# A change to a kernel

A Trainium2 kernel in raw Bass for eight cores. Each change is traced through the code before it is run; then its result is given, and at the end why.

## The inputs

From the reference program:

~~~python
D_MODEL = 1024
BATCH = 8
SEQ = 4096
DEPTH = 1
HEAD_DIM = 64
DIL_GROUPS = ((128, 1), (512, 4), (2048, 16))
DIL_HEADS = 4
DIL_WIDTH = len(DIL_GROUPS) * DIL_HEADS * HEAD_DIM
DIL_OUT = DIL_HEADS * HEAD_DIM
SWA_Q_HEADS = 16
SWA_KV_HEADS = 2
SWA_REP = SWA_Q_HEADS // SWA_KV_HEADS
SWA_WINDOW = 128
SWA_Q_WIDTH = SWA_Q_HEADS * HEAD_DIM
SWA_KV_WIDTH = SWA_KV_HEADS * HEAD_DIM
N_ALIBI_HEADS = SWA_Q_HEADS + len(DIL_GROUPS) * DIL_HEADS
ATTN_BLOCK = 128
SPLIT_SIZES = (DIL_WIDTH, DIL_WIDTH, DIL_WIDTH, SWA_Q_WIDTH, SWA_KV_WIDTH, SWA_KV_WIDTH, D_MODEL, D_MODEL)
SPLIT_POINTS = tuple(sum(SPLIT_SIZES[:i + 1]) for i in range(len(SPLIT_SIZES) - 1))
IN_COLS = sum(SPLIT_SIZES)
N_EXPERTS = 32
TOP_K = 4
D_FF = 1024
SWIGLU_LIMIT = 7.0
SWIGLU_ALPHA = 1.702
MOE_BLOCK = 128
LN_EPS = 1e-5
DEEPNORM_ALPHA = (2 * DEPTH) ** 0.25
DEEPNORM_BETA = (8 * DEPTH) ** -0.25
NEG_INF = -1e30
def setup_inputs(seed: int = 0) -> dict:
    key = jax.random.key(seed)
    ks = jax.random.split(key, 20)
    f32 = jnp.float32
    beta = DEEPNORM_BETA
    col_scale = jnp.concatenate([
        jnp.ones((2 * DIL_WIDTH,), f32), jnp.full((DIL_WIDTH,), beta, f32),
        jnp.ones((SWA_Q_WIDTH + SWA_KV_WIDTH,), f32), jnp.full((SWA_KV_WIDTH,), beta, f32),
        jnp.ones((2 * D_MODEL,), f32)])
    nrm = lambda k, shape: jax.random.normal(k, shape, f32)
    return {
        "x": nrm(ks[0], (BATCH, SEQ, D_MODEL)),
        "w_in": nrm(ks[1], (DEPTH, D_MODEL, IN_COLS)) * (D_MODEL ** -0.5) * col_scale,
        "sinks": 0.5 * nrm(ks[2], (DEPTH, SWA_Q_HEADS)),
        "w_proj_a": nrm(ks[3], (DEPTH, DIL_OUT, D_MODEL)) * (DIL_OUT ** -0.5),
        "w_proj_b": nrm(ks[4], (DEPTH, SWA_Q_WIDTH, D_MODEL)) * (SWA_Q_WIDTH ** -0.5),
        "w_out": nrm(ks[5], (DEPTH, D_MODEL, D_MODEL)) * (D_MODEL ** -0.5) * beta,
        "ln1_g": 1.0 + 0.05 * nrm(ks[6], (DEPTH, D_MODEL)),
        "ln1_b": 0.02 * nrm(ks[7], (DEPTH, D_MODEL)),
        "router_w": nrm(ks[8], (DEPTH, D_MODEL, N_EXPERTS)) * (D_MODEL ** -0.5),
        "router_b": 0.01 * nrm(ks[9], (DEPTH, N_EXPERTS)),
        "w_gate": nrm(ks[10], (DEPTH, N_EXPERTS, D_MODEL, D_FF)) * (D_MODEL ** -0.5),
        "b_gate": 0.02 * nrm(ks[11], (DEPTH, N_EXPERTS, D_FF)),
        "w_up": nrm(ks[12], (DEPTH, N_EXPERTS, D_MODEL, D_FF)) * (D_MODEL ** -0.5),
        "b_up": 0.02 * nrm(ks[13], (DEPTH, N_EXPERTS, D_FF)),
        "w_down": nrm(ks[14], (DEPTH, N_EXPERTS, D_FF, D_MODEL)) * (D_FF ** -0.5) * beta,
        "b_down": 0.02 * nrm(ks[15], (DEPTH, N_EXPERTS, D_MODEL)),
        "ln2_g": 1.0 + 0.05 * nrm(ks[16], (DEPTH, D_MODEL)),
        "ln2_b": 0.02 * nrm(ks[17], (DEPTH, D_MODEL)),
    }
~~~

## The kernel

This version passes the check below. Parts that the changes do not touch are left out, as marked.

~~~python
import numpy as np
from contextlib import ExitStack
import concourse.bass as bass
import concourse.mybir as mybir
from concourse.bass_utils import run_bass_kernel_spmd
F32 = mybir.dt.float32
BF16 = mybir.dt.bfloat16
I32 = mybir.dt.int32
U32 = mybir.dt.uint32
AF = mybir.ActivationFunctionType
ALU = mybir.AluOpType
AX = mybir.AxisListType
S = 4096
D = 1024
NT = S // 128
NCORES = 8
ALPHA = 2.0 ** 0.25
LN_EPS = 1e-5
NEG = -1.0e30
NE = 32
CAP = 640
# ... lines 22 to 27 stand in the diff
MASKS = [(127, 1), (128, 1), (128, 4), (128, 16)]
DIL = [1, 1, 4, 16]
def host_consts():
    ident = np.eye(128, dtype=np.float32)
    nd = np.zeros((128, 4, 256), dtype=np.float32)
    k = np.arange(128)[:, None]
    q = np.arange(256)[None, :]
    for m, (maxd, scale) in enumerate(MASKS):
# ... lines 36 to 45 left out
GROUPS = []
# ... lines 47 to 58 left out
for _n in range(len(GROUPS)):
    _a, _v = TAKEN[-1] if TAKEN else (0, 0)
    TAKEN.append((_a + by_act(_n), _v + (not by_act(_n))))
# ... lines 62 to 72 left out
        self.sem, self.n = sem, 0
# ... lines 74 to 76 left out
def build():
    nc = bass.Bass("TRN2", target_bir_lowering=False)
    x = nc.dram_tensor("x", [S, D], F32, kind="ExternalInput").ap()
    w_in = nc.dram_tensor("w_in", [D, IN_COLS], F32, kind="ExternalInput").ap()
    ident_d = nc.dram_tensor("ident", [128, 128], F32, kind="ExternalInput").ap()
    negd_d = nc.dram_tensor("negd", [128, 1024], F32, kind="ExternalInput").ap()
    sinkc_d = nc.dram_tensor("sinkc", [128, 16], F32, kind="ExternalInput").ap()
    out = nc.dram_tensor("out", [S, D], F32, kind="ExternalOutput").ap()
    o_d = nc.dram_tensor("o_scratch", [S, 1280], BF16, kind="ExternalOutput").ap()
    nd_d = nc.dram_tensor("nd_scratch", [S, 780], F32, kind="ExternalOutput").ap()
    w_in_v = w_in.rearrange("(dc p) c -> p dc c", p=128)
    wpa_d = nc.dram_tensor("w_proj_a", [256, D], F32, kind="ExternalInput").ap()
    wpb_d = nc.dram_tensor("w_proj_b", [D, D], F32, kind="ExternalInput").ap()
    wo_d = nc.dram_tensor("w_out", [D, D], F32, kind="ExternalInput").ap()
    lnp_d = nc.dram_tensor("lnp", [128, 4 * D], F32, kind="ExternalInput").ap()
    rw_d = nc.dram_tensor("router_w", [D, 32], F32, kind="ExternalInput").ap()
    rb_d = nc.dram_tensor("rb", [128, 32], F32, kind="ExternalInput").ap()
    cst_d = nc.dram_tensor("cst", [128, 320], F32, kind="ExternalInput").ap()
    wgate_d = nc.dram_tensor("w_gate", [32, D, D], F32, kind="ExternalInput").ap()
    wup_d = nc.dram_tensor("w_up", [32, D, D], F32, kind="ExternalInput").ap()
    wdown_d = nc.dram_tensor("w_down", [32, D, D], F32, kind="ExternalInput").ap()
# ... lines 98 to 106 stand in the diff
        def sb(name, shape, dt, st=es):
            return st.enter_context(nc.sbuf_tensor("sb_" + name, shape, dt))
        def ps(name, shape, dt, st=es):
            return st.enter_context(nc.psum_tensor("ps_" + name, shape, dt))
        def sem(name):
            return es.enter_context(nc.semaphore(name))
        s_bar = sem("barrier")
        def barrier(e, k):
            e.drain().then_inc(s_bar, 1)
            e.wait_ge(s_bar, 5 * k)
        ident = sb("ident", [128, 128], F32)
# ... lines 118 to 124 stand in the diff
        OT0 = sb("OT0", [128, 5120], BF16)
        XM = sb("XM", [128, 36864], BF16)
        xm = XM[:].rearrange("p (c t) -> p c t", c=8)
        xT, mT = xm[:, :, 512:S + 512], xm[:, :, 0:S]
        v_own = Own(sem("v_own"))
        a_own = Own(sem("a_own"))
        p_own = Own(sem("p_own"))
        NU = 16 * NJ
        with ExitStack() as p1:
            negd = sb("negd", [128, 4, 256], F32, p1)
            QT = [sb("QT%d" % i, [128, S + 128], BF16, p1) for i in range(2)]
            KT = [sb("KT0", [128, S], BF16, p1), OT0]
            V = [sb("V%d" % i, [128, NT, 2, 65], BF16, p1) for i in range(2)]
# ... lines 138 to 147 left out
            with ExitStack() as p0:
                xb = [sb("xb%d" % i, [128, 4, D], BF16, p0) for i in range(2)]
# ... lines 150 to 171 left out
        def sp_1(e):
# ... lines 173 to 175 left out
            for u in range(NU):
# ... lines 177 to 189 left out
                elif g > 0:
                    i = nd - 1
                    r = DIL[g]
                    nbs = NT // r
# ... lines 194 to 202 left out
        def pool_1(e):
# ... lines 204 to 207 left out
            def weights_in(j):
# ... lines 209 to 215 left out
                else:
# ... lines 217 to 220 left out
                    elif j >= 5:
# ... lines 222 to 224 left out
            def bias_of(j):
# ... lines 226 to 228 left out
                for h in range(2):
                    for kb in range(2):
                        m = e.tensor_scalar(out=bias[j % 2][:, h, kb * 256:(kb + 1) * 256], in0=negd[:, g, :],
                                            scalar1=float(slopes_of(g, p)[h]), scalar2=None, op0=ALU.mult)
                m.then_inc(s1_bias, 1)
            def sums_in(i):
                pp, t = i // 8, i % 8
                if i == 0:
                    e.wait_ge(s0_tr, NT)
# ... lines 238 to 244 left out
            def combine(i):
# ... lines 246 to 256 left out
                p_own.mark(e.tensor_tensor(out=oc[i % 2][:], in0=b[:, :, 0, :, 0:64],
                                           in1=b[:, :, 0, :, 64:65].to_broadcast([128, 4, 2, 64]), op=ALU.mult))
                combined.append(p_own.n)
# ... lines 260 to 297 left out
        def pe_1(e):
# ... lines 299 to 308 left out
            def group(n):
                kind, j, tg = GROUPS[n]
# ... lines 311 to 317 left out
                if tg == 0:
                    if kind == "Q":
                        e.wait_ge(d_wq[j % 2], 16 * sum(2 if JOBS[x][0] == 0 else 1 for x in range(j % 2, j + 1, 2)))
                    elif kind in "kK":
# ... lines 322 to 324 left out
                if kind in "kQK":
                    w = wq[j % 2] if kind == "Q" else wk[d]
# ... lines 327 to 329 left out
                else:
                    r = 1 if j < 0 else DIL[JOBS[j][0]]
                    nbs = NT // r
# ... lines 333 to 352 left out
            def values(u):
                j, t = u // 16, u % 16
                g = JOBS[j][0]
                nbs = NT // DIL[g]
# ... lines 357 to 399 left out
        def place_of(n):
            kind, j, tg = GROUPS[n]
            r = 1 if j < 0 else DIL[JOBS[j][0]]
            d = int(j >= 0 and JOBS[j][0] > 0)
            if kind in "vV":
                return (V[d][:, tg * 4:(tg + 1) * 4, :, 0:64],
                        pj[n % 2][:].rearrange("p (k h c) -> p k h c", k=4, h=2))
            dst = QT[j % 2] if kind == "Q" else KT[d]
            if r == 1:
                return dst[:, tg * 512:(tg + 1) * 512], pj[n % 2][:]
            w = 512 // r
            return (dst[:, 0:S].rearrange("p (r m) -> p r m", r=r)[:, :, tg * w:(tg + 1) * w],
                    pj[n % 2][:].rearrange("p (m r) -> p r m", r=r))
        def act_1(e):
            def take(n):
                e.wait_ge(s1_pj, n + 1)
                dst, src = place_of(n)
                e.copy(out=dst, in_=src).then_inc(s1_pja, 1)
            def turned(tg):
                for k in (0, 2):
                    i = tg * 4 + k
                    e.wait_ge(s0_tr, i + 1)
                    e.copy(out=xT[:, :, i * 128:(i + 1) * 128], in_=pst[k][:].rearrange("p (c t) -> p c t", c=8)).then_inc(s0_ea, 1)
            def result(u):
# ... lines 424 to 427 left out
                e.copy(out=raw[(nd - 1) % 3][:], in_=pO[u % 2][:]).then_inc(s1_oa, 1)
            e.wait_ge(d_sink, 16)
            e.activation(out=esink[:], in_=esink[:], func=AF.Exp).then_inc(s1_esink, 1)
# ... lines 431 to 437 left out
            for u in range(NU + 2):
                if u < NU:
# ... lines 440 to 443 left out
                    e.activation(out=PT[u % 4][:, :, 0:w], in_=tmp[u % 2][:, :, 0:w], func=AF.Exp, scale=0.125).then_inc(s1_exp, 1)
# ... lines 445 to 449 left out
        def dve_1(e):
            def take(n):
                e.wait_ge(s1_pj, n + 1)
                dst, src = place_of(n)
                e.tensor_copy(out=dst, in_=src).then_inc(s1_pjv, 1)
# ... lines 455 to 459 left out
            def result(u):
# ... lines 461 to 465 left out
                v_own.mark(e.tensor_tensor(out=den[b][:], in0=pO[b][:, :, :, 64],
                                           in1=esink[:, p, :].unsqueeze(1).to_broadcast([128, 2, 2]), op=ALU.add))
                e.wait_ge(v_own.sem, v_own.n)
                v_own.mark(e.reciprocal(out=den[b][:], in_=den[b][:]))
# ... lines 470 to 472 left out
                e.tensor_tensor(out=ob[i % 2][:, t % 2 * 2:t % 2 * 2 + 2, :, :], in0=pO[b][:, :, :, 0:64],
                                in1=den[b][:].unsqueeze(3).to_broadcast([128, 2, 2, 64]), op=ALU.mult).then_inc(s1_ov, 1)
# ... lines 475 to 500 left out
        NSL = 8 * NT // 4
        pW = ExitStack()
        W = [W0] + [sb("W%d" % i, [128, 8192], BF16, es if i < 3 else pW) for i in range(1, 5)]
        def quarter(q, kind):
            n = 3 * q + kind
            w, m = (0, n) if n < 3 else (1 + (n - 3) // 4, (n - 3) % 4)
            return W[w][:, m * 2048:(m + 1) * 2048].rearrange("p (c f) -> p c f", c=8)
        wga, wgb, wpb = [[quarter(q, kind) for q in range(4)] for kind in range(3)]
        wpa = W0[:, 6144:8192].rearrange("p (c f) -> p c f", c=2)
        wo = W[4][:].rearrange("p (c f) -> p c f", c=8)
        oT = [OT0[:].rearrange("p (c t) -> p c t", c=10), W[3][:, 2048:7168].rearrange("p (c t) -> p c t", c=10)]
        NYB = 3
        with ExitStack() as p2:
# ... lines 514 to 523 stand in the diff
            nhalf = sb("nhalf", [128, 1], F32, p2)
            lg = sb("lg", [128, 32], F32, p2)
            top8 = sb("top8", [128, 8], F32, p2)
            idx8 = sb("idx8", [128, 8], U32, p2)
            idxf = [sb("idxf%d" % i, [128, 4], F32, p2) for i in range(2)]
            mask = sb("mask", [128, 32], F32, p2)
            slotf = sb("slotf", [128, 32], F32, p2)
            ovf = sb("ovf", [128, 32], F32, p2)
            lim = sb("lim", [128, 32], F32, p2)
            CNT = sb("CNT", [128, 32], F32, p2)
            oh = sb("oh", [128, 4, 4, 32], F32, p2)
            j4 = sb("j4", [128, 4, 32], F32, p2)
            gd = sb("gd", [128, 4, 32], F32, p2)
            gts = oh[0:32, :, :, :].rearrange("p t k x -> p (t k x)")
            slotk = sb("slotk", [128, 4, 4], F32, p2)
# ... lines 539 to 544 stand in the diff
        d_oT = [sem("d_oT%d" % i) for i in range(2)]
# ... lines 546 to 562 stand in the diff
            return t // 2 if t >= 0 and t % 2 == 0 and t // 2 < NT else None
        def group_at(s, first):
            k = s - first
            return k // 8 if k >= 0 and k % 8 == 0 and k // 8 < 8 else None
        def quarter_in(e, q):
            e.dma_start(out=wga[q], in_=w_in_v[:, :, C_GA + q * 256:C_GA + (q + 1) * 256]).then_inc(d_w2[q], 16)
            e.dma_start(out=wgb[q], in_=w_in_v[:, :, C_GB + q * 256:C_GB + (q + 1) * 256]).then_inc(d_w2[q], 16)
            for h in range(2):
# ... lines 571 to 590 left out
        def sp_2(e):
            def x_in2(T):
                if T >= 4:
                    e.wait_ge(d_y32[T % 4], 16 * (T // 4))
                    e.wait_ge(s2_rt, 2 * (T - 3))
                    e.wait_ge(s2_yb, T - 3)
                e.dma_start(out=xz[T % 4][:], in_=x[T * 128:(T + 1) * 128, :]).then_inc(d_x2[T % 4], 16)
            attn_in(e, 1)
            for s in range(NSLOTS):
# ... lines 600 to 602 left out
                T = tile_at(s, Y_AT)
                if T is not None:
                    e.wait_ge(s2_y, T + 1)
                    e.dma_start(out=y32_d[T * 128:(T + 1) * 128, :], in_=xz[T % 4][:]).then_inc(d_y32[T % 4], 16)
                T = tile_at(s, 5)
                if T is not None:
                    x_in2(T)
                k = group_at(s, GT_AT)
                if k is not None:
                    e.wait_ge(s2_gts, k + 1)
                    e.dma_start(out=gT_d[:, k * 512:(k + 1) * 512], in_=gts).then_inc(d_gts, 16)
            for i in range(4):
                e.wait_ge(d_y32[i], 16 * 8)
            e.wait_ge(d_gts, 16 * 8)
        def pe_2(e):
            def front(s):
# ... lines 619 to 623 left out
                for bank, done, free, w_ in ((GA, s2_ga, s2_sa, wga[q]), (GB, s2_gb, s2_sb, wgb[q])):
                    if s >= 1:
                        e.wait_ge(free, s)
                    for dc in range(8):
                        m = e.matmul(out=bank[:], lhsT=w_[:, dc, qs], rhs=xT[:, dc, ts],
                                     start=(dc == 0), stop=(dc == 7))
                    m.then_inc(done, 1)
# ... lines 631 to 633 left out
                for bank, done, free, w_, c0, n in ((PA, s2_pa, s2_ma, wpa[:, :, d * 128:(d + 1) * 128], 8, 2),
                                                    (PB, s2_pb, s2_mb, wpb[q][:, :, qs], 0, 8)):
                    if s >= 1:
                        e.wait_ge(free, s)
                    for c in range(n):
                        m = e.matmul(out=bank[:], lhsT=w_[:, c, :], rhs=oT[g % 2][:, c0 + c, :],
                                     start=(c == 0), stop=(c == n - 1))
                    m.then_inc(done, 1)
            def output(t):
# ... lines 643 to 645 left out
                if t % 8 == 0:
                    e.wait_ge(s2_add, 8 * (T // 4 + 1))
                if t >= 2:
                    e.wait_ge(s2_z, t - 1)
                for dc in range(8):
                    m = e.matmul(out=(Z0, Z1)[hf][:], lhsT=mT[:, dc, T * 128:(T + 1) * 128], rhs=wo[:, dc, hf * 512:(hf + 1) * 512],
                                 start=(dc == 0), stop=(dc == 7))
                m.then_inc(s2_o, 1)
            def router_tr(t):
                T, hf = t // 2, t % 2
                if hf == 0:
                    e.wait_ge(s2_y, T + 1)
                if t >= 1:
                    e.wait_ge(s2_yTe, t)
                k = group_at(t + Y_AT, GT_AT)
                if k is not None:
                    e.wait_ge(s2_gts, k + 1)
                for c4 in range(4):
                    c = hf * 4 + c4
                    m = e.transpose(out=TB[:, c4 * 128:(c4 + 1) * 128], in_=xz[T % 4][:, c * 128:(c + 1) * 128], identity=ident[:])
                m.then_inc(s2_rt, 1)
            def logits(T):
                e.wait_ge(s2_yTe, 2 * T + 2)
                if T > OWN_CL:
                    e.wait_ge(s2_mask, T)
                elif T >= 1:
                    e.wait_ge(s2_clr, T)
# ... lines 673 to 675 left out
            def pos(T):
                bank = CL
                if T >= OWN_CL:
                    bank = GA
                    e.wait_ge(s2_sa, NSL)
                    e.wait_ge(s2_clr, T)
                e.wait_ge(s2_mask, T + 1)
# ... lines 683 to 689 stand in the diff
                m.then_inc(s2_gt, 1)
            for s in range(NSLOTS):
                if s == Y_AT:
                    e.wait_ge(d_c2, 16 * 4)
                k = group_at(s, GT_AT)
                if k is not None:
                    gates_tr(k)
                if s < NSL:
                    front(s)
                if 0 <= s - 8 < 2 * NT:
                    output(s - 8)
                T = tile_at(s, LOGITS_AT)
                if T is not None:
                    logits(T)
                if 0 <= s - Y_AT < 2 * NT:
                    router_tr(s - Y_AT)
                T = tile_at(s, POS_AT)
                if T is not None:
                    pos(T)
        def act_2(e):
            for s in range(NSLOTS):
                k = group_at(s, GT_AT)
                if k is not None:
                    e.wait_ge(s2_gt, k + 1)
                    if k >= 1:
# ... lines 715 to 725 stand in the diff
                    e.wait_ge(s2_rt, t + 1)
                    if T >= 1 and hf == 0:
                        e.wait_ge(s2_lg, T)
                    e.copy(out=yT[:, hf * 4:(hf + 1) * 4, :], in_=TB[:].rearrange("p (c t) -> p c t", c=4)).then_inc(s2_yTe, 1)
                T = tile_at(s, CAST_AT)
# ... lines 731 to 741 stand in the diff
                e.wait_ge(v_own.sem, v_own.n)
            def normed(T):
                e.wait_ge(s2_rs, T + 1)
                e.scalar_tensor_tensor(out=xz[T % 4][:], in0=xz[T % 4][:], scalar=mv[T % 2][:, 3:4], in1=ln1[:, 1, :],
                                       op0=ALU.mult, op1=ALU.add).then_inc(s2_y, 1)
            def choose(T):
                e.wait_ge(s2_lg, T + 1)
                own(e.tensor_tensor(out=lg[:], in0=CL[:, 0:32], in1=rb[:], op=ALU.add))
                own(e.max(out=top8[:], in_=lg[:]))
# ... lines 751 to 759 stand in the diff
                e.tensor_tensor(out=slotf[:], in0=bank[:, 32:64], in1=CNT[:], op=ALU.add)
                own(e.tensor_tensor(out=CNT[:], in0=bank[:, 64:96], in1=CNT[:], op=ALU.add))
                e.tensor_tensor(out=ovf[:], in0=slotf[:], in1=lim[:], op=ALU.is_ge).then_inc(s2_clr, 1)
            def place(T):
                if T >= 4 and T % 4 == 0:
                    e.wait_ge(d_gts, 16 * (T // 4))
                e.wait_ge(s2_clr, T + 1)
                own(e.scalar_tensor_tensor(out=slotf[:], in0=ovf[:], scalar=1.0e6, in1=slotf[:], op0=ALU.mult, op1=ALU.add))
                own(e.tensor_tensor(out=oh[:, T % 4, :, :], in0=iota_e.unsqueeze(1).to_broadcast([128, 4, 32]),
                                    in1=idxf[T % 2][:].unsqueeze(2).to_broadcast([128, 4, 32]), op=ALU.is_equal))
                own(e.tensor_tensor(out=j4[:], in0=oh[:, T % 4, :, :], in1=slotf[:].unsqueeze(1).to_broadcast([128, 4, 32]), op=ALU.mult))
# ... lines 771 to 789 stand in the diff
                if hf == 0:
                    e.wait_ge(d_x2[T % 4], 16 * (T // 4 + 1))
                e.wait_ge(s2_o, t + 1)
                e.scalar_tensor_tensor(out=xz[T % 4][:, hs], in0=xz[T % 4][:, hs], scalar=float(ALPHA), in1=(Z0, Z1)[hf][:],
                                       op0=ALU.mult, op1=ALU.add).then_inc(s2_z, 1)
            def norm(T):
                z, m = xz[T % 4], mv[T % 2]
                e.wait_ge(s2_z, 2 * T + 2)
                e.bn_stats(out=stats[:, 0:6], in_=z[:, 0:512])
                own(e.bn_stats(out=stats[:, 6:12], in_=z[:, 512:1024]))
                own(e.bn_aggr(out=m[:, 0:2], in_=stats[:, 0:12]))
                e.tensor_scalar(out=m[:, 2:3], in0=m[:, 1:2], scalar1=LN_EPS, scalar2=None, op0=ALU.add).then_inc(s2_var, 1)
                own(e.scalar_tensor_tensor(out=z[:], in0=z[:], scalar=m[:, 0:1], in1=ln1[:, 0, :],
                                           op0=ALU.subtract, op1=ALU.mult))
            for s in range(NSLOTS):
                if s == 8:
                    e.wait_ge(d_c2, 16 * 4)
                    e.tensor_copy(out=CNT[:], in_=ebase)
                    own(e.tensor_scalar(out=lim[:], in0=ebase, scalar1=float(CAP), scalar2=None, op0=ALU.add))
                Tp = tile_at(s, PLACE_AT)
                if Tp is not None:
                    positions(Tp)
                T = tile_at(s, POS_AT)
                if T is not None:
                    choose(T)
# ... lines 815 to 821 stand in the diff
                if s < NSL:
                    e.wait_ge(s2_pb, s + 1)
                    e.wait_ge(s2_sb, s + 1)
                    e.tensor_tensor(out=sb_[:], in0=PB[:], in1=sb_[:], op=ALU.mult).then_inc(s2_mb, 1)
                t = s - 8
                if 0 <= t < 2 * NT:
                    residual(t)
                    if t % 2 == 1:
# ... lines 830 to 851 stand in the diff
                    e.wait_ge(s2_var, T + 1)
                    e.tensor_tensor(out=mv[T % 2][:, 3:4], in0=mv[T % 2][:, 2:3], in1=nhalf[:], op=ALU.pow).then_inc(s2_rs, 1)
# ... lines 854 to 873 stand in the diff
                        load(e, 0, wgt, wgate_d, d_wg, 0)
                    elif s == NSL - 4:
                        load(e, 0, wup, wup_d, d_wu, 0)
                    elif s == NSL - 2:
# ... lines 878 to 890 stand in the diff
            zrow = sb("zrow", [128, D], BF16, p4)
            gsl = [sb("gsl%d" % i, [128, NB], F32, p4) for i in range(3)]
            gtt = [sb("gtt%d" % i, [128, SG], F32, p4) for i in range(2)]
            sgm = [sb("sgm%d" % i, [128, SG], F32, p4) for i in range(2)]
            ubt = [sb("ubt%d" % i, [128, SG], F32, p4) for i in range(2)]
            ysb = [sb("ysb%d" % i, [128, D], BF16, p4) for i in range(4)]
            pT = [ps("pT%d" % i, [128, 1024], BF16, p4) for i in range(2)]
# ... lines 898 to 900 left out
        wgt, wup, wdn = ([W[i][:].rearrange("p (c f) -> p c f", c=8) for i in two] for two in ((0, 3), (1, 5), (2, 4)))
        xsT = [XM[:, i * 5120:(i + 1) * 5120].rearrange("p (c t) -> p c t", c=8) for i in range(2)]
        xs = [XM[:, i * 5120:(i + 1) * 5120].rearrange("p (n d) -> p n d", n=NB) for i in (2, 3)]
# ... lines 904 to 906 left out
        d_xs = [sem("d_xs%d" % i) for i in range(2)]
        d_xsT = [sem("d_xsT%d" % i) for i in range(2)]
# ... lines 909 to 917 left out
        yrA = [W[i][:].bitcast(F32).rearrange("p (n d) -> p n d", n=4) for i in range(3)]
        NYA = 4 * len(yrA)
        TURN_AT = (2, 7, 12)
        NTB = len(TURN_AT)
        TB0 = NTB * 128
        def load(e, e_, dst, src, d, hf):
            e.dma_start(out=dst[e_ % 2][:, hf * 4:(hf + 1) * 4, :],
                        in_=src[e_].rearrange("(dc p) f -> p dc f", p=128)[:, hf * 4:(hf + 1) * 4, :]).then_inc(d[e_ % 2], 16)
        def load2(e, e_, dst, src, d):
            load(e, e_, dst, src, d, 0)
            load(e, e_, dst, src, d, 1)
        def sp_3(e):
            e.dma_start(out=bgu[:], in_=bgu_d).then_inc(d_bgu, 16)
            def rows_in(e_):
# ... lines 932 to 948 stand in the diff
            columns_in(1)
            e.wait_ge(s3_zr, 1)
            e.dma_start(out=ys_d[NSLOT:NSLOT + 128, :], in_=zrow[:]).then_inc(d_zrow, 16)
            for e_ in range(NE):
                if 1 <= e_ < NE - 1:
                    columns_in(e_ + 1)
# ... lines 955 to 961 stand in the diff
                    column_in(e_ + 2)
                if e_ == 2:
                    e.dma_start(out=ln2.rearrange("p a d -> p (a d)"), in_=lnp_d[:, 2048:4096]).then_inc(d_ln2, 16)
                c = e_ - 2
                if 0 <= c < 10:
                    if c >= 1:
                        e.wait_ge(s3_split, c)
# ... lines 969 to 971 left out
                if e_ == NE - 1:
                    e.wait_ge(s3_U, (NE - 1) * 16)
                    e.wait_ge(s3_Y, (NE - 1) * NB * 2)
                    for i, dst in enumerate(yrA):
                        e.dma_start(out=dst, in_=y32_d[i * 512:(i + 1) * 512, :].rearrange("(n p) d -> p n d", p=128)).then_inc(d_yrA, 16)
# ... lines 977 to 980 left out
            for i in range(4):
                e.wait_ge(d_ys[i], 16 * (NE * NB // 4))
            e.wait_ge(d_zrow, 16)
        def pe_3(e):
            def turn(e_, blk):
                n = e_ * NTB + blk
                if blk == 0:
                    e.wait_ge(d_xs[e_ % 2], 16 * (e_ // 2 + 1))
                if n >= 2:
                    e.wait_ge(s3_Te, n - 1)
                for dc in range(8):
                    m = e.transpose(out=pT[n % 2][:, dc * 128:(dc + 1) * 128],
                                    in_=xs[e_ % 2][:, blk, dc * 128:(dc + 1) * 128], identity=identb[:])
                m.then_inc(s3_T, 1)
            for blk in range(NTB):
                turn(0, blk)
            for e_ in range(NE):
                par = e_ % 2
                e.wait_ge(s3_Te, (e_ + 1) * NTB)
                e.wait_ge(d_xsT[par], 16 * (e_ // 2 + 1))
                e.wait_ge(d_wg[par], 32 * (e_ // 2 + 1))
                for n in range(16):
# ... lines 1003 to 1006 left out
                    for dc in range(8):
                        m = e.matmul(out=pG[n % 2][:, 0:SG], lhsT=wgt[par][:, dc, fc * 128:(fc + 1) * 128],
                                     rhs=xsT[par][:, dc, ss], start=(dc == 0), stop=(dc == 7))
# ... lines 1010 to 1014 left out
                    for dc in range(8):
                        m = e.matmul(out=pU[n % 2][:, 0:SG], lhsT=wup[par][:, dc, fc * 128:(fc + 1) * 128],
                                     rhs=xsT[par][:, dc, ss], start=(dc == 0), stop=(dc == 7))
                    m.then_inc(s3_U, 1)
                    if n in TURN_AT and e_ + 1 < NE:
# ... lines 1020 to 1031 left out
        def act_3(e):
            def turned(e_, blk):
                n = e_ * NTB + blk
# ... lines 1035 to 1037 left out
                e.copy(out=xsT[e_ % 2][:, :, blk * 128:(blk + 1) * 128],
                       in_=pT[n % 2][:].rearrange("p (c t) -> p c t", c=8)).then_inc(s3_Te, 1)
            for blk in range(NTB):
                turned(0, blk)
            for e_ in range(NE):
                for n in range(16):
# ... lines 1044 to 1047 left out
                    e.activation(out=sgm[n % 2][:], in_=gtt[n % 2][:], func=AF.Sigmoid, scale=1.702).then_inc(s3_sg, 1)
                    if n in TURN_AT and e_ + 1 < NE:
                        turned(e_ + 1, TURN_AT.index(n))
                e.wait_ge(d_gsl[e_ % 3], 16 * (e_ // 3 + 1))
                for blk in range(NB):
# ... lines 1053 to 1055 left out
                    for hf in range(2):
                        e.wait_ge(s3_Y, 2 * n + 1 + hf)
                        e.activation(out=ysb[n % 4][:, hf * 512:(hf + 1) * 512], in_=pY[hf][:], func=AF.Copy,
                                     scale=gsl[e_ % 3][:, blk:blk + 1]).then_inc(s3_ya, 1)
        def dve_3(e):
            def product(q):
# ... lines 1062 to 1067 left out
                e.scalar_tensor_tensor(out=hT[:, fc, sgi * SG:(sgi + 1) * SG], in0=ubt[q % 2][:], scalar=-6.0,
                                       in1=gtt[q % 2][:], op0=ALU.max, op1=ALU.mult).then_inc(s3_h, 1)
            def own(inst):
                v_own.mark(inst)
                e.wait_ge(v_own.sem, v_own.n)
            def split(c):
                e.wait_ge(d_whole, 48 * (c + 1))
                if c < 2:
                    p1, p2 = B1[:, c * 512:(c + 1) * 512], B2[:, c * 512:(c + 1) * 512]
                    own(e.tensor_copy(out=p2, in_=whole))
                    e.tensor_copy(out=p1[0:32, :], in_=p2[0:32, :])
                    own(e.tensor_tensor(out=rest, in0=whole, in1=p2, op=ALU.subtract))
                    e.tensor_copy(out=p1[32:64, :], in_=rest[32:64, :])
                    own(e.tensor_copy(out=p1[64:96, :], in_=rest[64:96, :]))
                    e.tensor_copy(out=p2[32:64, :], in_=p1[32:64, :])
                    e.tensor_tensor(out=p1[64:96, :], in0=rest[64:96, :], in1=p1[64:96, :], op=ALU.subtract).then_inc(s3_split, 1)
                else:
                    p1, p2 = G1[:, (c - 2) * 512:(c - 1) * 512], G2[:, (c - 2) * 512:(c - 1) * 512]
                    own(e.tensor_copy(out=p1, in_=whole))
                    own(e.tensor_tensor(out=rest, in0=whole, in1=p1, op=ALU.subtract))
                    own(e.tensor_copy(out=p2, in_=rest))
                    e.tensor_tensor(out=p2[64:96, :], in0=rest[64:96, :], in1=p2[64:96, :], op=ALU.subtract).then_inc(s3_split, 1)
# ... lines 1090 to 1094 left out
            for e_ in range(NE):
# ... lines 1096 to 1111 left out
        def pool_3(e):
# ... lines 1113 to 1116 left out
            for e_ in range(NE):
                for n in range(16):
                    q = e_ * 16 + n
                    e.wait_ge(s3_sg, q + 1)
                    e.tensor_tensor(out=gtt[n % 2][:], in0=gtt[n % 2][:], in1=sgm[n % 2][:], op=ALU.mult).then_inc(s3_gs, 1)
                    if n == 2 and 1 <= e_ < NE - 1:
                        e.wait_ge(s3_Y, e_ * NB * 2)
                        load2(e, e_ + 1, wdn, wdown_d, d_wd)
                if e_ + 2 < NE:
# ... lines 1126 to 1129 left out
        NG, NYR, NOT = 6, 6, 4
        with ExitStack() as p5:
            yr = [sb("yr%d" % i, [128, D], F32, p5) for i in range(NYR)]
            z2 = [sb("z2_%d" % i, [128, D], F32, p5) for i in range(2)]
            tn = sb("tn", [128, D], F32, p5)
            ot = [sb("ot%d" % i, [128, D], F32, p5) for i in range(NOT)]
# ... lines 1136 to 1148 left out
        s4_sum, s4_z, s4_var, s4_sq, s4_o = (sem("s4_" + n) for n in ("sum", "z", "var", "sqrt", "o"))
        def sp_4(e):
# ... lines 1151 to 1154 left out
            for i in range(NT + 2):
                if NYA + NYR <= i + 3 < NT:
# ... lines 1157 to 1162 left out
            for i in range(NOT):
                e.wait_ge(d_out[i], 16 * (NT // NOT))
        def pool_4(e):
            bz = e.alloc_register("bz")
            e.reg_mov(bz, NSLOT)
            for i in range(NT):
                if i >= NG:
                    e.wait_ge(s4_sum, i - NG + 1)
                for k in range(4):
                    e.indirect_dma_start(
                        out=G[i % NG][:, k, :], out_offset=None, in_=ys_d[:, :],
                        in_offset=bass.IndirectOffsetOnAxis(ap=idx_all[:, i * 4 + k:i * 4 + k + 1], axis=0),
                        bounds_check=bz, oob_is_err=False).then_inc(d_G[i % NG], 16)
        def pe_4(e):
            e.wait_ge(s3_split, 10)
            for i in range(NT):
                if i >= 2:
                    e.wait_ge(s4_z, i - 1)
                for hf in range(2):
                    for tab, b in ((G1, B1), (G2, B2)):
                        e.matmul(out=pZ[i % 2][:, hf * 512:(hf + 1) * 512], lhsT=tab[:, i * 128:(i + 1) * 128],
                                 rhs=b[:, hf * 512:(hf + 1) * 512], start=(tab is G1), stop=False)
# ... lines 1185 to 1190 left out
        def dve_4(e):
            def own(inst):
                v_own.mark(inst)
                e.wait_ge(v_own.sem, v_own.n)
            def finish(i):
# ... lines 1196 to 1199 left out
                e.reciprocal(out=mv[:, 2:3], in_=mv[:, 3:4])
                own(e.scalar_tensor_tensor(out=tn[:], in0=z2[i % 2][:], scalar=mv[:, 0:1], in1=ln2[:, 0, :],
                                           op0=ALU.subtract, op1=ALU.mult))
                if i >= NOT:
                    e.wait_ge(d_out[i % NOT], 16 * (i // NOT))
                e.scalar_tensor_tensor(out=ot[i % NOT][:], in0=tn[:], scalar=mv[:, 2:3], in1=ln2[:, 1, :],
                                       op0=ALU.mult, op1=ALU.add).then_inc(s4_o, 1)
            e.wait_ge(d_ln2, 16)
            for i in range(NT):
# ... lines 1209 to 1214 left out
                e.scalar_tensor_tensor(out=z2[i % 2][:], in0=y_of(i), scalar=float(ALPHA), in1=pZ[i % 2][:],
                                       op0=ALU.mult, op1=ALU.add).then_inc(s4_z, 1)
                e.wait_ge(s4_z, i + 1)
                e.bn_stats(out=stats2[:, 0:6], in_=z2[i % 2][:, 0:512])
                own(e.bn_stats(out=stats2[:, 6:12], in_=z2[i % 2][:, 512:1024]))
                own(e.bn_aggr(out=mv[:, 0:2], in_=stats2[:, 0:12]))
# ... lines 1221 to 1223 left out
            finish(NT - 1)
        def act_4(e):
            for i in range(NT):
# ... lines 1227 to 1249 left out
            barrier(e, 2)
            dve_3(e)
            barrier(e, 3)
            dve_4(e)
        def gpsimd(e):
            pool_1(e)
            barrier(e, 1)
# ... lines 1257 to 1263 stand in the diff
        def sync(e):
            sp_1(e)
            barrier(e, 1)
            sp_2w(e)
            sp_2(e)
            barrier(e, 2)
            sp_3(e)
# ... lines 1271 to 1280 left out
def kernel(**inputs):
    if not _NC:
        _NC.append(build())
# ... lines 1284 to 1289 left out
    lnp = np.concatenate([np.broadcast_to(f(k)[None, :], (128, D)) for k in ("ln1_g", "ln1_b", "ln2_g", "ln2_b")], axis=1)
    rb = np.broadcast_to(f("router_b")[None, :], (128, 32))
    bgu = np.concatenate([f("b_gate").reshape(32, 8, 128).transpose(2, 0, 1).reshape(128, 256),
                          f("b_up").reshape(32, 8, 128).transpose(2, 0, 1).reshape(128, 256)], axis=1)
# ... lines 1294 to 1297 left out
    cst[:, 288:320] = (np.arange(32, dtype=np.float32) * CAP)[None, :]
# ... lines 1299 to 1304 left out
    for c in range(NCORES):
        m = dict(shared)
        m["x"] = x[c]
        in_maps.append(m)
    res = run_bass_kernel_spmd(nc, in_maps, core_ids=list(range(NCORES)))
    return np.stack([np.asarray(r["out"]) for r in res.results], axis=0)
~~~

## The check

Each version is built for the chip and then run in the instruction-level simulator with its race detector on. The run must end, and the outputs must be finite and agree with the reference within bounds. A version can fail by a data race, a semaphore race, a deadlock, NaN or inf, wrong values, a read of memory that it has not written, or a refusal by the build. The simulator fills memory that was never written with NaN and refuses most reads of bytes that still belong to an earlier tile.

## Change 1, to the kernel above

~~~diff
--- before.py
+++ after.py
@@ -22,6 +22,7 @@
 NB = CAP // 128
 SG = CAP // 2
 NSLOT = NE * CAP
+ROW = D + 2 * NE
 IN_COLS = 5632
 C_AQ, C_AK, C_AV, C_BQ, C_BK, C_BV, C_GA, C_GB = 0, 768, 1536, 2304, 3328, 3456, 3584, 4608
 SLOPES = [2.0 ** (-8.0 * (h + 1) / 28.0) for h in range(28)]
@@ -98,9 +99,8 @@
     bgu_d = nc.dram_tensor("bgu", [128, 512], F32, kind="ExternalInput").ap()
     bdn_d = nc.dram_tensor("b_down", [32, D], F32, kind="ExternalInput").ap()
     y32_d = nc.dram_tensor("y32_scratch", [S, D], F32, kind="ExternalOutput").ap()
-    xs_d = nc.dram_tensor("xs_scratch", [NSLOT, D], BF16, kind="ExternalOutput").ap()
+    xs_d = nc.dram_tensor("xs_scratch", [NSLOT, ROW], BF16, kind="ExternalOutput").ap()
     ys_d = nc.dram_tensor("ys_scratch", [NSLOT + 128, D], BF16, kind="ExternalOutput").ap()
-    gs_d = nc.dram_tensor("gs_scratch", [NSLOT, 1], F32, kind="ExternalOutput").ap()
     gT_d = nc.dram_tensor("gT_scratch", [32, S], F32, kind="ExternalOutput").ap()
     es = ExitStack()
     with es:
@@ -118,7 +118,6 @@
         identb = sb("identb", [128, 128], BF16)
         esink = sb("esink", [128, 8, 2], F32)
         idx_all = sb("idx_all", [128, NT * 4], I32)
-        gate_all = sb("gate_all", [128, NT * 4], F32)
         cst = sb("cst", [128, 320], F32)
         utri, ones_f, iota_e, ebase = cst[:, 0:128], cst[:, 128:256], cst[:, 256:288], cst[:, 288:320]
         W0 = sb("W0", [128, 8192], BF16)
@@ -514,10 +513,10 @@
             rw = sb("rw", [128, 8, 32], F32, p2)
             rb = sb("rb", [128, 32], F32, p2)
             ln1 = sb("ln1", [128, 2, 1024], F32, p2)
-            sa = sb("sa", [128, 512], F32, p2)
+            sa = W[3][:, 7168:8192].bitcast(F32)
             sb_ = sb("sb", [128, 512], F32, p2)
             xz = [sb("xz%d" % i, [128, D], F32, p2) for i in range(4)]
-            ybf = [W[3][:, 7168:8192]] + [sb("ybf%d" % i, [128, D], BF16, p2)[:] for i in range(1, NYB)]
+            ybf = [sb("ybf%d" % i, [128, ROW], BF16, p2) for i in range(NYB)]
             yT = sb("yT", [128, 8, 128], F32, p2)
             stats = sb("stats", [128, 12], F32, p2)
             mv = [sb("mv%d" % i, [128, 4], F32, p2) for i in range(2)]
@@ -539,6 +538,7 @@
             okk = sb("okk", [128, 4, 4], F32, p2)
             e16 = sb("e16", [128, 4, 4], F32, p2)
             s4 = sb("s4", [128, 4], F32, p2)
+            ga = sb("ga", [128, 4, 4], F32, p2)
             GA, GB, PA, PB, Z0, Z1, TB, CL = [ps("B%d" % i, [128, 512], F32, p2) for i in range(8)]
         d_c2, d_wpa, d_wo2 = sem("d_c2"), sem("d_wpa"), sem("d_wo2")
         d_w2 = [sem("d_w2_%d" % i) for i in range(4)]
@@ -546,17 +546,16 @@
         d_x2 = [sem("d_x2_%d" % i) for i in range(4)]
         d_y32 = [sem("d_y32_%d" % i) for i in range(4)]
         d_xs2 = [sem("d_xs2_%d" % i) for i in range(NYB)]
-        d_gs2, d_gts = sem("d_gs2"), sem("d_gts")
+        d_gts = sem("d_gts")
         s2_ga, s2_gb, s2_pa, s2_pb, s2_o, s2_rt, s2_lg, s2_ps, s2_gt = (sem("s2_" + n) for n in (
             "ga", "gb", "pa", "pb", "o", "rt", "lg", "ps", "gt"))
         s2_sa, s2_sb, s2_yTe, s2_yb, s2_e, s2_gts = (sem("s2_" + n) for n in ("sa", "sb", "yTe", "yb", "e", "gts"))
-        s2_ma, s2_mb, s2_z, s2_var, s2_y, s2_mask, s2_dif, s2_clr, s2_idx, s2_gate, s2_gd = (sem("s2_" + n) for n in (
-            "ma", "mb", "z", "var", "y", "mask", "dif", "clr", "idx", "gate", "gd"))
-        s2_add, s2_rs = sem("s2_add"), sem("s2_rs")
+        s2_ma, s2_mb, s2_z, s2_var, s2_y, s2_mask, s2_dif, s2_clr, s2_idx, s2_gd = (sem("s2_" + n) for n in (
+            "ma", "mb", "z", "var", "y", "mask", "dif", "clr", "idx", "gd"))
+        s2_add, s2_rs, s2_tail = sem("s2_add"), sem("s2_rs"), sem("s2_tail")
         Y_AT, LOGITS_AT, CAST_AT, POS_AT, PLACE_AT = 10, 12, 12, 13, 14
-        EXP_AT, GATE_AT, GT_AT = 19, 20, 21
+        EXP_AT, GT_AT = 13, 21
         NSLOTS = NSL + 15
-        SENT, LATE = 4 * NT - 16, 12
         OWN_CL = (NSL - POS_AT + 1) // 2
         def tile_at(s, first):
             t = s - first
@@ -683,7 +682,7 @@
                 e.matmul(out=bank[:, 32:64], lhsT=utri, rhs=mask[:], start=True, stop=True)
                 e.matmul(out=bank[:, 64:96], lhsT=ones_f, rhs=mask[:], start=True, stop=True).then_inc(s2_ps, 1)
             def gates_tr(k):
-                e.wait_ge(s2_gd, k + 1)
+                e.wait_ge(s2_gd, 4 * k + 4)
                 e.wait_ge(s2_yTe, min(8 * k + GT_AT - Y_AT, 2 * NT))
                 for t in range(4):
                     m = e.transpose(out=TB[0:32, t * 128:(t + 1) * 128], in_=gd[:, t, :], identity=ident[:])
@@ -715,11 +714,11 @@
                         e.wait_ge(d_gts, 16 * k)
                     e.copy(out=gts, in_=TB[0:32, :]).then_inc(s2_gts, 1)
                 if s < NSL:
-                    for bank, done, dst, mine in ((GA, s2_ga, sa, s2_sa), (GB, s2_gb, sb_, s2_sb)):
+                    for bank, done, dst, mine in ((GA, s2_ga, sa, s2_sa), (GB, s2_gb, sb_[:], s2_sb)):
                         e.wait_ge(done, s + 1)
                         if s >= 1:
                             e.wait_ge(s2_add, s)
-                        e.activation(out=dst[:], in_=bank[:], func=AF.Sigmoid).then_inc(mine, 1)
+                        e.activation(out=dst, in_=bank[:], func=AF.Sigmoid).then_inc(mine, 1)
                 t = s - Y_AT
                 if 0 <= t < 2 * NT:
                     T, hf = t // 2, t % 2
@@ -731,11 +730,11 @@
                 if T is not None:
                     if T >= NYB:
                         e.wait_ge(d_xs2[T % NYB], 64 * (T // NYB))
-                    e.copy(out=ybf[T % NYB], in_=xz[T % 4][:]).then_inc(s2_yb, 1)
-                k = group_at(s, EXP_AT)
-                if k is not None:
-                    e.wait_ge(s2_dif, k + 1)
-                    e.activation(out=e16[:], in_=e16[:], func=AF.Exp).then_inc(s2_e, 1)
+                    e.copy(out=ybf[T % NYB][:, 0:D], in_=xz[T % 4][:]).then_inc(s2_yb, 1)
+                T = tile_at(s, EXP_AT)
+                if T is not None:
+                    e.wait_ge(s2_dif, T + 1)
+                    e.activation(out=e16[:, T % 4, :], in_=e16[:, T % 4, :], func=AF.Exp).then_inc(s2_e, 1)
         def dve_2(e):
             def own(inst):
                 v_own.mark(inst)
@@ -751,9 +750,8 @@
                 e.tensor_scalar(out=mask[:], in0=lg[:], scalar1=top8[:, 3:4], scalar2=None, op0=ALU.is_ge).then_inc(s2_mask, 1)
                 own(e.max_index(out=idx8[:], in_max=top8[:], in_values=lg[:]))
                 own(e.tensor_copy(out=idxf[T % 2][:], in_=idx8[:, 0:4]))
-                d = e.tensor_scalar(out=e16[:, T % 4, :], in0=top8[:, 0:4], scalar1=top8[:, 0:1], scalar2=None, op0=ALU.subtract)
-                if T % 4 == 3:
-                    d.then_inc(s2_dif, 1)
+                e.tensor_scalar(out=e16[:, T % 4, :], in0=top8[:, 0:4], scalar1=top8[:, 0:1], scalar2=None,
+                                op0=ALU.subtract).then_inc(s2_dif, 1)
             def positions(T):
                 bank = GA if T >= OWN_CL else CL
                 e.wait_ge(s2_ps, T + 1)
@@ -771,19 +769,20 @@
                 own(e.reduce_sum(out=slotk[:, T % 4, :], in_=j4[:], axis=AX.X))
                 e.tensor_scalar(out=idx_all[:, T * 4:(T + 1) * 4], in0=slotk[:, T % 4, :], scalar1=float(NSLOT), scalar2=None,
                                 op0=ALU.min).then_inc(s2_idx, 1)
-            def gates(k):
-                ga = gate_all[:, k * 16:(k + 1) * 16].rearrange("p (t k) -> p t k", t=4)
-                e.wait_ge(s2_e, k + 1)
-                own(e.reduce_sum(out=s4[:], in_=e16[:], axis=AX.X))
-                own(e.reciprocal(out=s4[:], in_=s4[:]))
-                own(e.tensor_tensor(out=e16[:], in0=e16[:], in1=s4[:].unsqueeze(2).to_broadcast([128, 4, 4]), op=ALU.mult))
-                own(e.tensor_scalar(out=okk[:], in0=slotk[:], scalar1=float(NSLOT), scalar2=None, op0=ALU.is_lt))
-                e.tensor_tensor(out=ga, in0=e16[:], in1=okk[:], op=ALU.mult).then_inc(s2_gate, 1)
-                e.wait_ge(s2_gate, k + 1)
-                own(e.tensor_tensor(out=oh[:], in0=oh[:], in1=ga.unsqueeze(3).to_broadcast([128, 4, 4, 32]), op=ALU.mult))
-                if k >= 1:
-                    e.wait_ge(s2_gt, k)
-                e.reduce_sum(out=gd[:], in_=oh[:].rearrange("p t k x -> p t x k"), axis=AX.X).then_inc(s2_gd, 1)
+            def gates(T):
+                k = T % 4
+                e.wait_ge(s2_e, T + 1)
+                own(e.reduce_sum(out=s4[:, k:k + 1], in_=e16[:, k, :], axis=AX.X))
+                own(e.reciprocal(out=s4[:, k:k + 1], in_=s4[:, k:k + 1]))
+                own(e.tensor_scalar(out=okk[:, k, :], in0=slotk[:, k, :], scalar1=float(NSLOT), scalar2=None, op0=ALU.is_lt))
+                own(e.scalar_tensor_tensor(out=ga[:, k, :], in0=e16[:, k, :], scalar=s4[:, k:k + 1], in1=okk[:, k, :],
+                                           op0=ALU.mult, op1=ALU.mult))
+                own(e.tensor_tensor(out=oh[:, k, :, :], in0=oh[:, k, :, :], in1=ga[:, k, :].unsqueeze(2).to_broadcast([128, 4, 32]),
+                                    op=ALU.mult))
+                if T >= 4:
+                    e.wait_ge(s2_tail, T - 3)
+                    e.wait_ge(s2_gt, T // 4)
+                e.reduce_sum(out=gd[:, k, :], in_=oh[:, k, :, :].rearrange("p k x -> p x k"), axis=AX.X).then_inc(s2_gd, 1)
             def residual(t):
                 T, hf = t // 2, t % 2
                 hs = slice(hf * 512, (hf + 1) * 512)
@@ -815,7 +814,7 @@
                 if s < NSL:
                     e.wait_ge(s2_pa, s + 1)
                     e.wait_ge(s2_sa, s + 1)
-                    e.tensor_tensor(out=sa[:], in0=PA[:], in1=sa[:], op=ALU.mult).then_inc(s2_ma, 1)
+                    e.tensor_tensor(out=sa, in0=PA[:], in1=sa, op=ALU.mult).then_inc(s2_ma, 1)
                 T = tile_at(s, Y_AT)
                 if T is not None:
                     normed(T)
@@ -830,22 +829,12 @@
                         norm(t // 2)
                 if Tp is not None:
                     place(Tp)
-                k = group_at(s, GATE_AT)
-                if k is not None:
-                    gates(k)
-        def weights_out(e, n):
-            e.wait_ge(s2_gate, n // 16 + 1)
-            e.indirect_dma_start(
-                out=gs_d[:, :], out_offset=bass.IndirectOffsetOnAxis(ap=idx_all[:, n:n + 1], axis=0),
-                in_=gate_all[:, n:n + 1], in_offset=None, bounds_check=BC[0], oob_is_err=False).then_inc(d_gs2, 16)
-        BC = []
+                    gates(Tp)
         def pool_2(e):
             bc = e.alloc_register("bc")
             e.reg_mov(bc, NSLOT - 1)
-            BC.append(bc)
             p_own.mark(e.memset(nhalf[:], -0.5))
             e.wait_ge(p_own.sem, p_own.n)
-            sent = 0
             for s in range(NSLOTS):
                 T = tile_at(s, Y_AT)
                 if T is not None:
@@ -854,20 +843,21 @@
                 if s < NSL:
                     e.wait_ge(s2_ma, s + 1)
                     e.wait_ge(s2_mb, s + 1)
-                    e.tensor_tensor(out=mT[:, s % 8, s // 8 * 512:(s // 8 + 1) * 512], in0=sa[:], in1=sb_[:],
+                    e.tensor_tensor(out=mT[:, s % 8, s // 8 * 512:(s // 8 + 1) * 512], in0=sa, in1=sb_[:],
                                     op=ALU.add).then_inc(s2_add, 1)
                 T = tile_at(s, PLACE_AT + 1)
                 if T is not None:
+                    e.wait_ge(s2_gd, T + 1)
+                    if T >= NYB:
+                        e.wait_ge(d_xs2[T % NYB], 64 * (T // NYB))
+                    e.tensor_copy(out=ybf[T % NYB][:, D:ROW].bitcast(F32), in_=gd[:, T % 4, :]).then_inc(s2_tail, 1)
+                    e.wait_ge(s2_tail, T + 1)
                     e.wait_ge(s2_idx, T + 1)
                     e.wait_ge(s2_yb, T + 1)
                     for k in range(4):
                         e.indirect_dma_start(
                             out=xs_d[:, :], out_offset=bass.IndirectOffsetOnAxis(ap=idx_all[:, T * 4 + k:T * 4 + k + 1], axis=0),
-                            in_=ybf[T % NYB], in_offset=None, bounds_check=bc, oob_is_err=False).then_inc(d_xs2[T % NYB], 16)
-                elif s > GT_AT:
-                    while sent < min(SENT, 2 * (s - GT_AT + 1)):
-                        weights_out(e, sent)
-                        sent += 1
+                            in_=ybf[T % NYB][:], in_offset=None, bounds_check=bc, oob_is_err=False).then_inc(d_xs2[T % NYB], 16)
                 if s in (NSL - 6, NSL - 4, NSL - 2, NSL):
                     e.wait_ge(s2_pb, s)
                     if s == NSL - 6:
@@ -878,13 +868,8 @@
                         load(e, 0, wup, wup_d, d_wu, 1)
                     else:
                         load(e, 0, wgt, wgate_d, d_wg, 1)
-            for n in range(SENT, 4 * NT - LATE):
-                weights_out(e, n)
             for i in range(NYB):
                 e.wait_ge(d_xs2[i], 64 * len(range(i, NT, NYB)))
-        def pool_2e(e):
-            for n in range(4 * NT - LATE, 4 * NT):
-                weights_out(e, n)
         with ExitStack() as p4:
             W.append(sb("W5", [128, 8192], BF16, p4))
             bgu = sb("bgu", [128, 512], F32, p4)
@@ -932,17 +917,18 @@
                 r0 = e_ * CAP
                 if e_ >= 2:
                     e.wait_ge(s3_T, (e_ - 1) * NTB)
-                e.dma_start(out=xs[e_ % 2][:, 0:NTB, :], in_=xs_d[r0:r0 + TB0, :].rearrange("(n p) d -> p n d", p=128)).then_inc(d_xs[e_ % 2], 16)
+                e.dma_start(out=xs[e_ % 2][:, 0:NTB, :], in_=xs_d[r0:r0 + TB0, 0:D].rearrange("(n p) d -> p n d", p=128)).then_inc(d_xs[e_ % 2], 16)
+            xs_w = xs_d[:, D:ROW].bitcast(F32)
             def column_in(e_):
                 r0 = e_ * CAP
                 if e_ >= 3:
                     e.wait_ge(s3_ya, 2 * (e_ - 2) * NB)
-                e.dma_start(out=gsl[e_ % 3][:], in_=gs_d[r0:r0 + CAP, :].rearrange("(n p) o -> p (n o)", p=128),
+                e.dma_start(out=gsl[e_ % 3][:], in_=xs_w[r0:r0 + CAP, e_:e_ + 1].rearrange("(n p) o -> p (n o)", p=128),
                             allow_slow_non_contiguous=True).then_inc(d_gsl[e_ % 3], 16)
             def columns_in(e_):
                 if e_ >= 2:
                     e.wait_ge(s3_U, (e_ - 1) * 16)
-                e.dma_start_transpose(out=xsT[e_ % 2][:, :, TB0:CAP], in_=xs_d[e_ * CAP + TB0:(e_ + 1) * CAP, :]).then_inc(d_xsT[e_ % 2], 16)
+                e.dma_start_transpose(out=xsT[e_ % 2][:, :, TB0:CAP], in_=xs_d[e_ * CAP + TB0:(e_ + 1) * CAP, 0:D]).then_inc(d_xsT[e_ % 2], 16)
             columns_in(0)
             rows_in(0)
             rows_in(1)
@@ -955,7 +941,6 @@
                 if e_ + 2 < NE:
                     rows_in(e_ + 2)
                 if e_ == 0:
-                    e.wait_ge(d_gs2, 64 * NT)
                     column_in(0)
                     column_in(1)
                 if e_ + 2 < NE:
@@ -1257,7 +1242,6 @@
             pool_2w(e)
             pool_2(e)
             barrier(e, 2)
-            pool_2e(e)
             pool_3(e)
             barrier(e, 3)
             pool_4(e)
~~~

### Trace

1. Hunks in order.
- `ROW = D + 2 * NE` = 1088 bf16. `xs_d` becomes [20480, 1088]; `gs_d` goes.
- `gate_all` (512 B a partition) goes.
- `sa` moves to `W[3][:, 7168:8192].bitcast(F32)`; three `ybf` of `ROW` columns; new `ga`.
- Semaphores `d_gs2` and `s2_gate` go, `s2_tail` comes. `EXP_AT` = 13; `GATE_AT`, `SENT` and `LATE` go.
- `gates_tr` waits `s2_gd` at 4k+4.
- ACT: sigmoid writes `sa`, the cast writes `[:, 0:D]`, Exp runs per tile.
- DVE: `s2_dif` per tile, and `gates(T)` per tile after `place(Tp)`.
- Pool: tail copy, whole-row scatter; `weights_out` and `pool_2e` go.
- SP phase 3: reads of `0:D` and of `xs_w`; the `d_gs2` wait goes.

2. Space. Per partition: −512 (`gate_all`), −2048 (`sa`), −2·2048 + 3·2176 = +2432 (`ybf`), +64 (`ga`). The net is −64 B, so nothing grows.

3. `sa` in W3. Who else holds those bytes? `quarter` gives n = 11 → w = 3, m = 0, columns 0:2048. `oT[1]` holds 2048:7168. The old tenant `ybf[0]` is now its own tensor. 1024 bf16 make 512 fp32, the shape needed. `wgt` uses W3 only for odd experts, while the printed phase 2 loads are expert 0 into W0 and W1 (`wgt`, `wup`). `sa` is now an AP, and the ACT, DVE and Pool uses drop `[:]`. ACT rewrites it after `e.wait_ge(s2_add, s)`, which Pool raises after its read. The region is exclusive.

4. Exp per tile. `choose(T)` writes `e16[:, T % 4, :]` at slot 2T+13 and raises `s2_dif` to T+1; ACT at the end of the same slot waits for that; `gates(T)` waits `s2_e` T+1 at slot 2T+14. Can ACT and DVE block each other? `choose(T)` needs `s2_lg` T+1, from PE slot 2T+12, which needs `s2_yTe` 2T+2, from ACT slot 2T+11. DVE before it finishes slot 2T+12, whose `gates(T-1)` needs `s2_e` T from ACT slot 2T+11. Every dependency points to an earlier slot or earlier place. For T = 0: slots 13, 13, 14. For T = 31: 75, 75, 76, below `NSLOTS` = 79. The next write of the same e16 row, by `choose(T+4)`, follows DVE's own `s2_e` wait. No cycle.

5. `gates(T)` arithmetic. Each of sum, reciprocal, `okk`, `ga` and `oh` product is wrapped in `own`, so each same-engine read waits for its producer, as the Trainium skill's VectorE page requires. `slotk` and `oh` come from `place` under `own`. `ga` = e16 · (1/sum) · okk, the same product as before. The operands start at partition 0, so the quadrant hazard does not arise. The final `reduce_sum` over k gives `gd[:, k, :]`, 32 dense weights with the chosen experts nonzero.

6. `gd` reuse. For T = 4, DVE slot 22: it waits `s2_tail` ≥ 1 (Pool slot 15) and `s2_gt` ≥ 1 (`gates_tr(0)`, PE slot 21). That transpose waits `s2_gd` ≥ 4, raised at DVE slot 20, and `s2_yTe` ≥ 11, from ACT t = 10 at slot 20. For T = 31, slot 76: `s2_tail` ≥ 28 (Pool slot 69) and `s2_gt` ≥ 7 (PE slot 69). The last `gates_tr(7)` at slot 77 needs `s2_gd` = 32 from slot 76. Both readers of a column are finished before it is rewritten.

7. `gts` aliases `oh[0:32]`. Does per-tile work on `oh` now meet the ACT copy? ACT writes `gts` for group k at slot 21+8k after `s2_gt` k+1, thus after gates(4k+3). The next `oh` write is `place(4k+4)` at slot 8k+22, behind `e.wait_ge(d_gts, 16 * (T // 4))`. For k = 0: copy at 21, DMA, then place(4) waits 16. DVE stalls there for the SP DMA; SP slot 21 needs `s2_y` only for earlier tiles, and its `x_in2` waits are old ones, none of which names a later DVE slot. At SP slot 21 `x_in2(8)` needs `d_y32` 32, `s2_rt` 10 and `s2_yb` 5. `tile_at(21, 5)` gives 8. `s2_rt` 10 is router_tr t = 9, slot 19; `s2_yb` 5 is the cast of T = 4, slot 20; y32 of tile 4 went out at slot 18. All earlier.

8. Pool order. Slot 2T+15 waits `s2_gd` T+1 (DVE slot 2T+14), then `d_xs2[T % NYB]` at 64·(T//3), its own scatters three tiles back. Its add for that slot, if any, precedes this wait, and DVE slot 2T+14 needs Pool only through slot 2T+14. Sample T = 3: Pool slot 21 needs gates(3), slot 20. DVE's wait on `s2_tail` T−3 reaches back to Pool slot 2T+7. It is acyclic.

9. Row buffer. ACT writes columns 0:1024 and Pool columns 1024:1088, disjoint. Both first wait for the old scatters' full count, 64 per use, so all four DMAs have landed; the next increments come only after these writers. The scatter waits `s2_tail`, `s2_idx` and `s2_yb`, covering the tail, the indices and the cast. The tail copy is fp32 to fp32 in SBUF at byte offset 2048, legal on GpSimd, and the bits survive the bf16 row. Row index scale follows the 1088-wide destination.

10. The read side. `xs_w` has row step 544 fp32 and column `e_`; slot row e_·640+j was written by a token that chose `e_`, whose tail holds that weight at column `e_`. Values match the former `gs_d`. The dropped `d_gs2` wait guarded only `gs_d`; Pool's closing loop waits each `d_xs2[i]` at 64·len(range(i, 32, 3)) before `barrier(e, 2)`, ahead of every `column_in`. `gsl` reuse still waits `s3_ya`.

11. Shapes for DMA. The `(n p) o -> p (n o)` view merges a size-one `o`, giving 640 four-byte runs, far under 65,535 per engine. The transpose source keeps 2-byte elements, 256 rows of 1024 contiguous columns, with pitch 2176 B; the Trainium skill's DMA page lists dtype, partition multiple, SBUF destination and alignment, which hold here. It does not say whether the source pitch must equal the row length, so that stays a small risk. Unfilled slots are unwritten in `xs_d`: `gsl` now reads such bytes from a tail rather than `gs_d`. How DRAM outputs start is not printed, but any such factor scales only rows of `ys_d` that no index names.

12. Leftovers. `gate_all`, `gs_d`, `d_gs2`, `s2_gate`, `BC` and `pool_2e` have no remaining printed use; lines left out cannot be checked. The new SBUF name `sb_ga` clashes with no printed tensor.

13. Weighing. No fault follows from the printed lines. The riskiest new access is the rewrite of `gd[:, k, :]` under two readers, closed by `e.wait_ge(s2_tail, T - 3)` and `e.wait_ge(s2_gt, T // 4)`. The residual doubt is the build's view of the strided transpose source and the bitcast DRAM slice. The version should pass.

Verdict before the run: it passes the check (chance of passing: 82 in 100).

### Result

The version produced NaN or inf.

~~~text
NonfiniteError: sb_ybf0 has 1 nan elements, 0.0007180606617647058%
~~~

## Trying a fix

The message names `sb_ybf0` alone. Its percentage is 1 / (128 · 1088) = 1 / 139264, so the tensor was judged as `ROW` = 1088 bf16 columns. Pool writes the fp32 weights of `gd` into columns `D:ROW` bit for bit, and the scatter then reads the row as bf16. The upper half of a weight is a finite bf16; its lower half is arbitrary mantissa bits, and one with eight ones in bf16's exponent field and a nonzero rest reads as NaN. A tile has 512 chosen weights, and about one pattern in 258 is such a NaN. The bf16 row with a fp32 tail set it off; `xs_d` has the same declared type. One repair is one dtype under which both parts are finite: fp32, because two packed finite bf16 values also form a finite fp32 word. Retyping both tensors keeps full weights.

~~~diff
--- before.py
+++ after.py
@@ -100,5 +100,6 @@
     bdn_d = nc.dram_tensor("b_down", [32, D], F32, kind="ExternalInput").ap()
     y32_d = nc.dram_tensor("y32_scratch", [S, D], F32, kind="ExternalOutput").ap()
-    xs_d = nc.dram_tensor("xs_scratch", [NSLOT, ROW], BF16, kind="ExternalOutput").ap()
+    xs_d = nc.dram_tensor("xs_scratch", [NSLOT, ROW // 2], F32, kind="ExternalOutput").ap()
+    xs_h = xs_d.bitcast(BF16)
     ys_d = nc.dram_tensor("ys_scratch", [NSLOT + 128, D], BF16, kind="ExternalOutput").ap()
     gT_d = nc.dram_tensor("gT_scratch", [32, S], F32, kind="ExternalOutput").ap()
@@ -517,5 +518,5 @@
             sb_ = sb("sb", [128, 512], F32, p2)
             xz = [sb("xz%d" % i, [128, D], F32, p2) for i in range(4)]
-            ybf = [sb("ybf%d" % i, [128, ROW], BF16, p2) for i in range(NYB)]
+            ybf = [sb("ybf%d" % i, [128, ROW // 2], F32, p2) for i in range(NYB)]
             yT = sb("yT", [128, 8, 128], F32, p2)
             stats = sb("stats", [128, 12], F32, p2)
@@ -731,5 +732,5 @@
                     if T >= NYB:
                         e.wait_ge(d_xs2[T % NYB], 64 * (T // NYB))
-                    e.copy(out=ybf[T % NYB][:, 0:D], in_=xz[T % 4][:]).then_inc(s2_yb, 1)
+                    e.copy(out=ybf[T % NYB][:].bitcast(BF16)[:, 0:D], in_=xz[T % 4][:]).then_inc(s2_yb, 1)
                 T = tile_at(s, EXP_AT)
                 if T is not None:
@@ -851,5 +852,5 @@
                     if T >= NYB:
                         e.wait_ge(d_xs2[T % NYB], 64 * (T // NYB))
-                    e.tensor_copy(out=ybf[T % NYB][:, D:ROW].bitcast(F32), in_=gd[:, T % 4, :]).then_inc(s2_tail, 1)
+                    e.tensor_copy(out=ybf[T % NYB][:, D // 2:ROW // 2], in_=gd[:, T % 4, :]).then_inc(s2_tail, 1)
                     e.wait_ge(s2_tail, T + 1)
                     e.wait_ge(s2_idx, T + 1)
@@ -918,6 +919,6 @@
                 if e_ >= 2:
                     e.wait_ge(s3_T, (e_ - 1) * NTB)
-                e.dma_start(out=xs[e_ % 2][:, 0:NTB, :], in_=xs_d[r0:r0 + TB0, 0:D].rearrange("(n p) d -> p n d", p=128)).then_inc(d_xs[e_ % 2], 16)
-            xs_w = xs_d[:, D:ROW].bitcast(F32)
+                e.dma_start(out=xs[e_ % 2][:, 0:NTB, :], in_=xs_h[r0:r0 + TB0, 0:D].rearrange("(n p) d -> p n d", p=128)).then_inc(d_xs[e_ % 2], 16)
+            xs_w = xs_d[:, D // 2:ROW // 2]
             def column_in(e_):
                 r0 = e_ * CAP
@@ -929,5 +930,5 @@
                 if e_ >= 2:
                     e.wait_ge(s3_U, (e_ - 1) * 16)
-                e.dma_start_transpose(out=xsT[e_ % 2][:, :, TB0:CAP], in_=xs_d[e_ * CAP + TB0:(e_ + 1) * CAP, 0:D]).then_inc(d_xsT[e_ % 2], 16)
+                e.dma_start_transpose(out=xsT[e_ % 2][:, :, TB0:CAP], in_=xs_h[e_ * CAP + TB0:(e_ + 1) * CAP, 0:D]).then_inc(d_xsT[e_ % 2], 16)
             columns_in(0)
             rows_in(0)
~~~

The scatter now moves 544 fp32 words whose values are all finite, and the bf16 views touch only `0:D`. Bytes, space (2176 B a row buffer) and semaphores stay as they were. New risks are the narrowing bitcast from fp32 to bf16, above all as the source of the DRAM transpose, and later phases, which the failed run may not have reached. Both sides of the scatter are fp32, so nothing is cast. A pass is likely. Chance of passing: 81 in 100.

The patched version passed the check.

The run confirms that the fp32 declarations of `ybf` and `xs_d`, with the views `xs_h` and `xs_w`, pass the check; the patched version was not run on a chip. The same bytes move in the same order, so the patch quiets the check and gives up no part of the change. Which access tripped the scan stays unproven, and no run tested the `xs_d` hunks apart from the `ybf` ones.

## Why change 1 failed

The check fails a version for NaN or inf, and an operand that is read can be judged in the dtype of the view it is read through, as the scatter's was here, so raw bits packed into a tensor should be finite under every floating type they are read as. Before the change the weights lay in `gate_all` and `gs_d`, both F32. The Trainium skill's DMA page ties a cast to differing source and destination types; here both were BF16, a plain copy. By that rule only the checker objects.

The trace in hindsight. Step 9 is true in what it says of the bytes but stopped too soon: "The tail copy is fp32 to fp32 in SBUF at byte offset 2048, legal on GpSimd, and the bits survive the bf16 row." Survival of bits was taken as enough. It was never asked how those bits look under the tensor's own type, although the scatter a few lines later reads `ybf[T % NYB][:]` with no bitcast.

Step 10 has no such gap for `xs_d`, whose tail is read only through the F32 view `xs_w`; its argument about values and waits stands. Step 13 is therefore false in "No fault follows from the printed lines" and in "The version should pass", and the riskiest new access was the bf16 row with its fp32 tail, not the rewrite of `gd`. It put the remaining doubt on the strided transpose source and the bitcast slice. The patched version still transposes from a strided bf16 view, so that was not an obstacle; its DRAM bitcast now covers the whole of `xs_d`. The space, slots and semaphore values of steps 2 to 8 hold.

To carry over. When a change packs fp32 words into a tensor declared BF16, ask what each half reads as under the type of every access that reads it, since this simulator reported a NaN pattern in such a tensor although its bytes are only copied.
